# A change to a kernel

A Trainium2 kernel in raw Bass. Each change is traced through the code before it is run; then its result is given, and at the end why.

## The inputs

From the reference program:

~~~python
D_MODEL = 1024
BATCH = 1
SEQ = 1024
DEPTH = 1
N_MIXERS = 2
POOL_EXPAND = 2
D_POOL = POOL_EXPAND * D_MODEL
POOL_WINDOWS = (2, 4, 8, 16)
N_POOL_GROUPS = len(POOL_WINDOWS)
POOL_GROUP = D_POOL // N_POOL_GROUPS
HEAD_DIM = 64
N_HEADS = D_MODEL // HEAD_DIM
N_KV = 4
HPG = N_HEADS // N_KV
D_ATT = N_HEADS * HEAD_DIM
D_KV = N_KV * HEAD_DIM
N_BRANCH = 3
CMP_BLOCK = 32
CMP_STRIDE = 16
CMP_HIDDEN = 4 * HEAD_DIM
SEL_BLOCK = 64
SEL_TOPN = 8
WINDOW = 256
Q_BLOCK = 64
NSA_SPLITS = (D_ATT, D_KV, D_KV, D_KV, D_KV, D_KV, D_KV, D_ATT, N_BRANCH * N_HEADS)
NSA_VALUE_SLOTS = (2, 4, 6)
D_NSA_IN = sum(NSA_SPLITS)
N_POOL_LAYERS = (DEPTH + N_MIXERS - 1) // N_MIXERS
N_NSA_LAYERS = DEPTH // N_MIXERS
DN_ALPHA = (2.0 * DEPTH) ** 0.25
DN_BETA = (8.0 * DEPTH) ** -0.25
LN_EPS = 1e-5
NEG_INF = -1e30
FORCE_SCORE = 1e9
DEPTH_2 = 2
GRID_W = 64
CTX_LEN = 256
N_HEADS_2 = D_MODEL // HEAD_DIM
A_KV_HEADS = 4
A_GROUPS = N_HEADS_2 // A_KV_HEADS
A_WINDOW = 128
A_BLOCK = 128
def setup_inputs(seed=0):
    out = dict(first_inputs(seed))
    for name, value in second_inputs(seed + 1).items():
        if name != "x":
            out[name + "_2"] = value
    return out
def setup_inputs(seed=0):
    import zlib
    import numpy as np
    out = dict(_drawn_inputs(seed))
    spreads = {}
    factors = {'ln_b': 2.734,
     'pool_scale': 79.561,
     'b_ada_2': 8.0,
     'a_sink_2': 44.691,
     'b_rel_bias_2': 4.474,
     'ctx_2': 2.864}
    for name, (base, spread) in spreads.items():
        noise = np.random.default_rng([zlib.crc32(name.encode()), seed]).standard_normal(out[name].shape)
        drawn = base * np.exp(spread * noise) if base else spread * noise
        out[name] = __import__('jax').numpy.asarray(drawn.astype(out[name].dtype))
    for name, factor in factors.items():
        out[name] = (out[name] * factor).astype(out[name].dtype)
    return out
~~~

## The kernel

This version passes the check below. Parts that the changes do not touch are left out, as marked.

~~~python
from collections import namedtuple
from contextlib import ExitStack
import numpy as np
import concourse.bass as bass
from concourse import mybir
F32 = mybir.dt.float32
F32R = mybir.dt.float32r
ALU = mybir.AluOpType
ACT = mybir.ActivationFunctionType
P = 128
D = 1024
S = 1024
C = 256
TC = S + C
KT = D // P
HALF = 512
UNIT = KT * P
HD = 64
HEADS = 16
PAIRS = HEADS // 2
# ... lines 21 to 25 left out
NO_MAX = 3e38
SLOTS = 4
GROUPS = 4
WINDOWS = (2, 4, 8, 16)
PAD = 16
W_SLOTS = 3
L1_UNITS = 14
L1_CHUNKS = 8 * 2 + 2 * 4 + 4 * 4
ADA_UNITS = 48
# ... lines 35 to 37 left out
A_UNIT = GROUPS * L1_UNITS + 4
AO_UNIT = A_UNIT + 20
B_UNIT = AO_UNIT + OUT_UNITS[0]
BO_UNIT = B_UNIT + 4 * PAIRS
# ... lines 42 to 48 left out
LAT_CHUNKS = [(0, HALF), (HALF, HALF)]
ALL_CHUNKS = LAT_CHUNKS + [(S, C)]
MOD_ORDER = ((2, 0, 1), (0, 2, 1))
# ... lines 52 to 57 left out
GRID = 64
ROWS = S // GRID
KEY_COL = (0, 8, 24, 32)
COL_TYPE = (0, 1, 1, 2)
KEY_ROWS, KEY_COLS = 12, 32
LAT_KEYS = KEY_ROWS * KEY_COLS
KEYS = LAT_KEYS + C
KEY_TILES = KEYS // P
TAB_R, TAB_C = 23, 63
# ... lines 67 to 70 left out
TILES = (S // P + C // P, S // P)
TILE0 = (0, PAIRS * TILES[0])
# ... lines 73 to 75 left out
STAGED = PAIRS - 2
# ... lines 77 to 86 left out
def lay_out(layer, unit, index):
    turns = ([(0, 4), (4, 4), (8, 2)], [(0, 4), (4, 4), (8, 4), (12, 4), (16, 2)])[layer]
    stages = []
    for stage in PLANS[layer]:
        row = []
        for kind, pair in stage:
            if kind == "t":
                row += [Chunk(0, kind, pair, n, None, t0, tn, 0, tn) for n, (t0, tn) in enumerate(turns)]
            else:
                spans = LAT_CHUNKS if layer == 1 and kind in "qg" else ALL_CHUNKS
                row += [Chunk(0, kind, pair, n, unit, t0, tn, 0, KT) for n, (t0, tn) in enumerate(spans)]
# ... lines 98 to 113 stand in the diff
B_CHUNK = AO_CHUNK + len(AO_CHUNKS)
B_STAGES, BO_CHUNK = lay_out(1, B_UNIT, B_CHUNK)
# ... lines 116 to 121 stand in the diff
def residual_counts():
    place, count = {}, [0, 0]
    for groups in RES:
        for i, group in enumerate(groups):
            count[i % 2] += 16 * len(group)
            place.update((c.index, (i % 2, count[i % 2])) for c in group)
    return place
RES_PLACE = residual_counts()
CHUNKS = tuple({part: sorted((c for c in row if (c.kind, c.pair) == part), key=lambda c: c.n)
                for row, stage in zip(rows, plan) for part in stage} for rows, plan in zip(STAGES, PLANS))
# ... lines 132 to 148 left out
    for row in A_STAGES + B_STAGES + [AO_CHUNKS, BO_CHUNKS]:
# ... lines 150 to 153 left out
def in_parts(row, parts):
    cost = [(c, k, c.tn * 0.00134 if c.kind != "t" else 0.11) for c in row for k in range(c.steps)]
    total, past = sum(t for _, _, t in cost), 0.0
    cut = [[] for _ in range(parts)]
    for c, k, t in cost:
        part = cut[min(parts - 1, int((past + t / 2) / total * parts))]
        past += t
        if part and part[-1][0] is c:
            part[-1] = (c, part[-1][1], k + 1)
        else:
            part.append((c, k, k + 1))
    return cut
# ... lines 166 to 174 stand in the diff
    parts, last = PARTS[0][pair], TILES[0] - 1
    times = {}
    for n, part in enumerate(parts):
        for c in ended(part):
            if c.kind in "qk" and c.n == 1:
                times[c.kind, c.pair] = tuple(min(n + d, last) for d in (1, 3, 4))
    return times
def rope_count(n):
    return n + 1 if n < 2 else 2 * n
class Chain:
    def __init__(self, eng, sem):
        self.eng, self.sem, self.base = eng, sem, 0
    def __call__(self, ins):
        ins.then_inc(self.sem, 1)
        self.base += 1
        self.eng.wait_ge(self.sem, self.base)
def build(nc, a):
    ctx = ExitStack()
    sems = {}
    def sem(name):
        sems[name] = ctx.enter_context(nc.semaphore(name))
        return sems[name]
# ... lines 197 to 206 left out
        return nc.alloc_sbuf_tensor_at(name, shape, dt, offset=where)
    w_hi = sb("w_hi", [P, W_SLOTS, UNIT], F32R)
    w_lo_at = at[0]
    w_lo = sb("w_lo", [P, W_SLOTS, UNIT], F32R)
# ... lines 211 to 216 left out
    ada = sb("ada", [P, ADA_UNITS, 2])
# ... lines 218 to 252 left out
    u_hi = sb("u_hi", [P, KT, TC], F32R)
    u_lo_at = at[0]
    u_lo = sb("u_lo", [P, KT, TC], F32R)
# ... lines 256 to 260 left out
    g_row = sb("g_row", [P, D], offset=after_u + 40960)
    b_row = sb("b_row", [P, D], offset=after_u + 45056)
# ... lines 263 to 273 left out
    y_buf = (a_y, b_y)
    y_all = sb("y_all", [P, KT, TC], offset=u_lo_at)
# ... lines 276 to 298 left out
    early = (sb("early0", [P, 2, TC], offset=after_u), sb("early1", [P, 2, S], offset=bk0_at))
# ... lines 300 to 303 left out
    def bank(n, count=1):
        return psum[:, n * HALF:(n + count) * HALF]
# ... lines 306 to 308 left out
    ps_pt = [bank(4), bank(5)]
    ps_out = bank(3)[:, HALF - P:HALF]
    ps_rows = [bank(2 * n, 2) for n in range(ROW_SLOTS)]
    ps_back = bank(4, 2)
    c_silu = [bank(2 * who, 2) for who in range(2)]
    ada_products = bank(4, 2)
    residual = [nc.dram_tensor(f"residual{n}", [KT, P, TC if n == 0 else S], F32, kind="Internal").ap()
                for n in range(2)]
    staged = [nc.dram_tensor(f"staged{n}", [STAGED, P, TC if n == 0 else S], F32, kind="Internal").ap()
              for n in range(2)]
# ... lines 319 to 324 stand in the diff
    u_first = sem("u_first")
    x_hi_done, x_split, x_scaled, c_ready = sem("x_hi_done"), sem("x_split"), sem("x_scaled"), sem("c_ready")
    u_used, m_split, g_hi_done, g_split = sem("u_used"), sem("m_split"), sem("g_hi_done"), sem("g_split")
    ln_var, ln_rstd = sem("ln_var"), sem("ln_rstd")
    ln_turned, ln_scaled, ln_norm, ln_back, ln_stored = sem("ln_turned"), sem("ln_scaled"), sem("ln_norm"), sem("ln_back"), sem("ln_stored")
    par_ready = sem("par_ready")
    mod_done, mod_split = sem("mod_done"), sem("mod_split")
    res_ready, res_stored = sem("res_ready"), sem("res_stored")
    res_loaded = [sem("res_loaded0"), sem("res_loaded1")]
    early_loaded = sem("early_loaded")
    rope_loaded, mask_loaded, rows_loaded = sem("rope_loaded"), sem("mask_loaded"), sem("rows_loaded")
    rope_turned, rope_scaled = sem("rope_turned"), sem("rope_scaled")
    rope_added, rows_hi = sem("rope_added"), sem("rows_hi")
    q_split, k_split, b_hi_done = sem("q_split"), sem("k_split"), sem("b_hi_done")
    tab_loaded, bias_ready = sem("tab_loaded"), sem("bias_ready")
    score_done, logit_done, prob_done = sem("score_done"), sem("logit_done"), sem("prob_done")
    rec_done, prob_scaled = sem("rec_done"), sem("prob_scaled")
# ... lines 342 to 347 stand in the diff
    dve_step, pool_step = sem("dve_step"), sem("pool_step")
    block = ctx.enter_context(nc.Block())
    def start_at_one(eng, ready, value, signals):
        for s in signals:
            eng.wait_ge(ready, value).then_inc(s, 1)
    def after(eng, signal, count):
        return eng.wait_ge(signal, count + 1)
    def consumed(eng, c):
        after(eng, pj_free[c.index % 2], c.index // 2 + 1)
# ... lines 357 to 385 left out
        pair, t = divmod(g - TILE0[layer], TILES[layer])
# ... lines 387 to 392 left out
    def y_spans(layer):
        return ((ALL_CHUNKS[0], ALL_CHUNKS[2], ALL_CHUNKS[1]), LAT_CHUNKS)[layer]
    def mod_count(layer, ch):
        return len(MODS[0]) * layer + KT * (MOD_ORDER[layer].index(ch) + 1)
    def load_tab(sp, j, h):
        table = a["bias_tab"][bass.ds(2 * j + h, 1)]
        runs = bass.AP(tensor=table.tensor, offset=table.offset, ap=[[TAB_C, 8], [1, 16], [1, TAB_RUN]])
        sp.dma_start(tab[h][:, 0:TAB_RUN], runs).then_inc(tab_loaded, 16)
    @block.sync
    def _(sp):
# ... lines 403 to 408 stand in the diff
            after(sp, ada_done, n)
            sp.dma_start(w_ada[:, :], a["w_ada"][n]).then_inc(ada_loaded, 16)
        for k in range(KT):
            if k < W_SLOTS:
                load_unit(k)
            sp.dma_start(act_buf[:, k, 0:S], a["x_t"][:, k, :]).then_inc(x_loaded[k], 16)
        load_ada(0)
        for g in range(GROUPS):
            for u in range(L1_UNITS + (4 if g == GROUPS - 1 else 0)):
# ... lines 418 to 422 left out
                if g == GROUPS - 1 and u == 9:
                    sp.wait_ge(g_split, 8 * GROUPS)
                    sp.dma_start(act_buf[:, :, S:TC], a["ctx_t"]).then_inc(ctx_loaded, 16)
        for dst, src in ((rope_cos, "rope_cos"), (rope_sin, "rope_sin")):
            sp.dma_start(dst[:, :], a[src]).then_inc(rope_loaded, 16)
        load_unit(A_UNIT + 2)
        def store_residual(layer, n):
            t0, tn = ALL_CHUNKS[MOD_ORDER[layer][n]] if layer == 0 else LAT_CHUNKS[n]
            sp.wait_ge(res_ready, KT * (3 * layer + n + 1))
            sp.dma_start(residual[layer][:, :, t0:t0 + tn].rearrange("k p n -> p k n"), act_buf[:, :, t0:t0 + tn]).then_inc(res_stored, 16)
        def store_y(layer, pair):
# ... lines 434 to 444 stand in the diff
                sp.dma_start(early[layer][:, o, :], residual[layer][o]).then_inc(early_loaded, 16)
        def load_res(layer, i):
            for c in RES[layer][i]:
                sp.dma_start(res[:, i % 2, c.t0:c.t0 + c.tn], residual[layer][c.pair, :, c.t0:c.t0 + c.tn]).then_inc(
                    res_loaded[i % 2], 16)
        def store_out(i):
            sp.wait_ge(out_ready, i + 1)
            sp.dma_start(a["out"][i], out_tile[:, i % OUT_SLOTS, :]).then_inc(out_stored[i % OUT_SLOTS], 16)
        def store_last():
            i = S // P - 1
            for h in range(2):
                half = slice(h * HALF, (h + 1) * HALF)
                sp.wait_ge(last_ready, h + 1)
                sp.dma_start(a["out"][i, :, half], out_tile[:, i % OUT_SLOTS, half]).then_inc(out_stored[i % OUT_SLOTS], 16)
        def load_out(layer):
# ... lines 460 to 465 stand in the diff
                    load_unit(unit + W_SLOTS)
                if done >= 0 and done + 2 < len(RES[layer]):
                    for c in RES[layer][done]:
                        consumed(sp, c)
                    load_res(layer, done + 2)
                if layer == 1 and n >= KT + 2:
                    store_out(n - KT - 2)
        for n in range(3):
            store_residual(0, n)
        load_unit(A_UNIT + 3)
        sp.wait_ge(res_stored, 16 * 3)
        sp.dma_start(a_mask[:, :], a["a_mask"]).then_inc(mask_loaded, 16)
        for n in range(A_UNIT + 4, A_UNIT + 4 + 3):
# ... lines 479 to 490 stand in the diff
        store_residual(1, 0)
        load_unit(B_UNIT + W_SLOTS)
        store_residual(1, 1)
        for n in range(B_UNIT + 1, B_UNIT + 4):
            load_unit(n + W_SLOTS)
        for j in range(PAIRS - 1):
            n = B_UNIT + 4 * (j + 1) + W_SLOTS
            load_unit(n)
            load_unit(n + 1)
            sp.wait_ge(bias_ready, (j + 1) * (2 * B_BUILDS))
# ... lines 501 to 514 stand in the diff
        store_last()
        for s in range(OUT_SLOTS):
            sp.wait_ge(out_stored[s], 16 * (S // P // OUT_SLOTS + (s == OUT_SLOTS - 1)))
        sp.wait_ge(res_stored, 16 * 5)
        sp.wait_ge(y_stored, 16 * 2 * STAGED)
    @block.gpsimd
    def _(pool):
        step = Chain(pool, pool_step)
        def split(n):
            slot = n % W_SLOTS
            pool.wait_ge(w_loaded[slot], 16 * (n // W_SLOTS + 1))
            pool.tensor_copy(w_hi[:, slot, :], w_raw[:, slot, :]).then_inc(w_hi_done, 1)
            pool.wait_ge(w_hi_done, n + 1)
            pool.tensor_tensor(w_lo[:, slot, :], w_raw[:, slot, :], w_hi[:, slot, :].bitcast(F32),
                               ALU.subtract).then_inc(w_split, 1)
        def residuals(layer, ch):
            t0, tn = ALL_CHUNKS[ch]
            for k in range(KT):
                pool.wait_ge(mod_done, mod_count(layer, ch) - KT + k + 1)
                x = act_buf[:, k, t0:t0 + tn]
                if ch == 2:
                    ins = pool.tensor_scalar(x, x, ALPHA_2, None, ALU.mult)
                else:
                    ins = pool.tensor_scalar(x, x, par[:, 4 + 6 * layer, k:k + 1], par[:, 5 + 6 * layer, k:k + 1],
                                             ALU.mult, ALU.add)
                ins.then_inc(res_ready, 1)
# ... lines 541 to 557 left out
        split(A_UNIT + 1)
        root(0, 4)
        root(0, 5)
        split(A_UNIT + 2)
        root(0, 6)
        root(0, 7)
        def rope(kind, pair):
            n, raw = ROPES.index((kind, pair)), a_raw[kind, pair]
            pool.wait_ge(rope_turned, n + 1)
            pool.tensor_tensor(a_swap[:, :], a_swap[:, :], rope_sin[:, :], ALU.mult).then_inc(rope_scaled, 1)
# ... lines 568 to 582 stand in the diff
        pool.wait_ge(rope_loaded, 16 * 2)
        for j in range(PAIRS):
# ... lines 585 to 596 stand in the diff
        for n in range(AO_UNIT + W_SLOTS, AO_UNIT + KT + W_SLOTS):
            split(n)
        for i in range(6):
            root(1, i)
            split(AO_UNIT + KT + W_SLOTS + i)
        root(1, 6)
        root(1, 7)
        split(B_UNIT + 2)
# ... lines 605 to 607 left out
        def bias_tile(j, b):
            half, kind, slot = b // 3, b % 3, b % 2
# ... lines 610 to 612 left out
            for h in range(2):
                back, tile = LAST_BIAS_USE[b]
                pool.wait_ge(logit_done, (j - back) * B_STEPS + (STEP0[1] + 2 * tile + h + 1))
                src = tab[h][:, :].rearrange("p (r c) -> p r c", c=TAB_C)
                src = src[:, r0 - KEY_ROWS + 1:r0 + 1, c0 - KEY_COLS + 1:c0 + 1][:, ::-1, ::-1]
                dst = bias[:, h, slot, 0:LAT_KEYS].rearrange("p (r c) -> p r c", c=KEY_COLS)
# ... lines 619 to 621 left out
                pool.tensor_tensor(dst, dst, rm, ALU.add).then_inc(bias_ready, 1)
# ... lines 623 to 630 left out
        for j in range(PAIRS):
            n, more = B_UNIT + 4 * (j + 1), j + 1 < PAIRS
            bias_tile(j, 2)
            if more:
                split(n + W_SLOTS)
            if not more:
                split_y(1, 0, 1)
            bias_tile(j, 3)
            if not more:
                split_y(1, 2, 3, 4)
            bias_tile(j, 4)
            if more:
# ... lines 643 to 653 stand in the diff
            pool.tensor_tensor(out, out, b_row[:, :], ALU.add).then_inc(out_ready, 1)
        for n in range(BO_UNIT + W_SLOTS, BO_UNIT + KT + W_SLOTS):
            split(n)
        pool.wait_ge(rows_loaded, 16 * 2)
        root(2, 0)
        split(BO_UNIT + KT + W_SLOTS)
        root(2, 1)
        add_row(0)
        split(BO_UNIT + KT + W_SLOTS + 1)
# ... lines 663 to 666 left out
    def _(pe):
        def product(out, w, x, first, last):
            (wh, wl), (xh, xl) = w, x
            pe.matmul(out, wh, xh, start=first, stop=False)
            pe.matmul(out, wh, xl, start=False, stop=False)
            return pe.matmul(out, wl, xh, start=False, stop=last)
# ... lines 673 to 689 left out
        def dense(c, unit, w0, xs, kts, h, low=None):
            slot, out, t = unit % W_SLOTS, pj[c % 2], slice(h * HALF, (h + 1) * HALF)
            pe.wait_ge(w_split, unit + 1)
# ... lines 693 to 698 left out
            mm.then_inc(pj_done, 1)
        def as_loaded():
            order = [(n, k) for k0 in (0, 3) for n in range(2) for k in range(k0, k0 + 3)] + [(n, k) for k in (6, 7) for n in range(2)]
            for n, k in order:
# ... lines 703 to 705 left out
                for h in range(2):
# ... lines 707 to 709 left out
                    if k == KT - 1:
                        mm.then_inc(pj_done, 1)
        as_loaded()
        for g in range(GROUPS):
            unit = g * L1_UNITS
# ... lines 715 to 742 left out
        def work(layer, part):
            for c, lo, hi in part:
                out = pj[c.index % 2]
                if lo == 0:
                    after(pe, pj_free[c.index % 2], c.index // 2)
                    if c.unit is not None:
                        pe.wait_ge(w_split, c.unit + 1)
                if c.kind == "t":
                    rows = a_raw["v", c.pair] if layer == 0 else b_vt
                    if lo == 0:
                        for v in CHUNKS[layer]["v", c.pair]:
                            consumed(pe, v)
                    for t in range(c.t0 + lo, c.t0 + hi):
                        mm = pe.transpose(out[:, (t - c.t0) * P:(t - c.t0 + 1) * P], rows[:, t * P:(t + 1) * P], ident[:, :])
                else:
                    slot = c.unit % W_SLOTS
                    for n in range(lo, hi):
                        k = c.k0 + n
                        w = slice(k * P, (k + 1) * P)
                        mm = product(out[:, 0:c.tn], (w_hi[:, slot, w], w_lo[:, slot, w]),
                                     (u_hi[:, k, c.t0:c.t0 + c.tn], u_lo[:, k, c.t0:c.t0 + c.tn]), n == 0, n == c.steps - 1)
                if hi == c.steps:
                    mm.then_inc(pj_done, 1)
        def scores(layer, g):
# ... lines 767 to 776 left out
            if layer == 0:
                spans = [(c, n, lambda k, k0=k0, n=n: k[:, k0:k0 + n]) for c, k0, n in a_tile(t)[1]]
            else:
                spans = [(0, LAT_KEYS, lambda k: b_window(k[:, 0:S], t // 4, t % 4)), (LAT_KEYS, C, lambda k: k[:, S:TC])]
            for m, (q, k) in enumerate(((qh, kh), (qh, kl), (ql, kh))):
                for c, n, keys in spans:
                    for h in range(2):
                        r = slice(h * HD, (h + 1) * HD)
                        if m == 0 and h == 1 and c == KEYS - C and g >= 3:
                            pe.wait_ge(gated, g - 2)
# ... lines 787 to 813 left out
        def outputs(layer, g):
# ... lines 815 to 817 left out
            if g:
                pe.wait_ge(gated, g)
            pe.wait_ge(logit_done, min(s + 6, STEP0[layer] + 2 * PAIRS * TILES[layer]))
# ... lines 821 to 833 left out
        def project(layer, row, n, lo=0, hi=KT):
# ... lines 835 to 889 left out
            rest_of_start(1, 3)
        def attention(layer):
            first, end = TILE0[layer], TILE0[layer] + PAIRS * TILES[layer]
            for g in range(first, end):
                pair, t, _ = steps_of(layer, g)
                if g + 1 < end:
                    scores(layer, g + 1)
# ... lines 897 to 902 stand in the diff
                            pe.wait_ge(y_split_pool, len(below))
                        work(layer, [part])
                else:
                    work(layer, PARTS[layer][pair][t])
                if g > first:
                    outputs(layer, g - 1)
# ... lines 909 to 923 stand in the diff
            whole = [c for c in OUTS[layer] if c.kind == "o"]
            for i, c in enumerate(AGAIN[layer]):
                work(layer, [(c, 0, KT)])
                if i == 0:
                    for l in whole:
                        if l.pair == KT - 1 and l.n != 1:
                            consumed(pe, l)
# ... lines 931 to 948 left out
    def _(act):
# ... lines 950 to 953 left out
        for dst, src in loads:
            act.dma_start(dst, src).then_inc(const_loaded, 16)
        def wait_chunk(c):
            act.wait_ge(pj_done, c + 1)
# ... lines 958 to 965 left out
        for g in range(GROUPS):
            for i in range(4):
# ... lines 968 to 971 left out
                for h in range(2):
                    wait_chunk(l1_chunk(g, "u", i, h))
                    src, signal = (ps_first[h], u_first) if g == 0 and i == 1 else (pj[h], pj_free[h])
                    act.activation(u_pad[i % 2][:, PAD + h * HALF:PAD + (h + 1) * HALF], src, ACT.Copy).then_inc(signal, 1)
# ... lines 976 to 988 left out
        def modulate(layer, ch, *ks):
            t0, tn = ALL_CHUNKS[ch]
            q = 6 * layer + (2 if ch == 2 else 0)
            for k in ks:
# ... lines 993 to 998 left out
                act.activation(u_hi[:, k, t0:t0 + tn], x, ACT.Identity, scale=f, bias=o).then_inc(mod_done, 1)
# ... lines 1000 to 1013 left out
        def take(layer, c):
            span, src = slice(c.t0, c.t0 + c.tn), pj[c.index % 2][:, 0:c.tn]
            if c.kind in "tpo":
                return
            act.wait_ge(pj_done, c.index + 1)
            if c.kind == "g":
                y = y_buf[layer][c.pair % 2]
                if c.n == 0 and c.pair >= 2:
                    act.wait_ge(y_stored, 16 * (STAGED * layer + c.pair - 1))
                elif c.n == 0 and c.pair == 0:
                    act.wait_ge(res_stored, 16 * (3 + 2 * layer))
                act.activation(y[:, span], src, ACT.Tanh, scale=0.5).then_inc(gate_tanh, 1)
            elif layer == 0:
# ... lines 1027 to 1031 left out
                act.activation(raw[:, span], src, ACT.Copy, scale=Q_SCALE if c.kind == "q" else 1.0).then_inc(
                    pj_free[c.index % 2], 1)
            elif c.kind == "q":
                hi = bq[c.pair % 2][0]
                act.activation(hi[:, span].rearrange("p (b r c) -> p b r c", b=4, r=8),
                               src.rearrange("p (r b c) -> p b r c", b=4, r=8), ACT.Copy).then_inc(b_hi_done, 1)
            elif c.kind == "k":
                act.activation(bk[c.pair % 2][0][:, span], src, ACT.Copy, scale=Q_SCALE).then_inc(b_hi_done, 1)
            else:
                if c.n == 0 and c.pair == 1:
                    act.wait_ge(pj_done, CHUNKS[1]["t", 0][-1].index + 1)
                elif c.n == 0 and c.pair:
                    act.wait_ge(pt_done, STEP0[1] + 2 * ((c.pair - 2) * TILES[1] + V_TILE) + 18 // V_TURNS)
                if c.n < 2:
                    for cb in range(4):
                        dst = b_vt[:, cb * HALF + c.n * C:cb * HALF + (c.n + 1) * C].rearrange("p (r c) -> p r c", c=KEY_COLS)
                        ins = act.activation(dst, src.rearrange("p (r c) -> p r c", c=GRID)[
                            :, :, KEY_COL[cb]:KEY_COL[cb] + KEY_COLS], ACT.Copy)
                else:
                    ins = act.activation(b_vt[:, 16 * P:18 * P], src, ACT.Copy)
                ins.then_inc(pj_free[c.index % 2], 1)
# ... lines 1053 to 1125 left out
        def attention(layer):
            first, end = TILE0[layer], TILE0[layer] + PAIRS * TILES[layer]
            for g in range(first, end):
                pair, t, _ = steps_of(layer, g)
                more = g + 1 < end
# ... lines 1131 to 1179 left out
    def _(dve):
# ... lines 1181 to 1189 left out
        def window(g, i):
# ... lines 1191 to 1197 left out
            src, lo, sh = u, 0, 1
            for n in range(g + 1):
                dst = win[n % 2]
                lo += sh
                step(dve.tensor_tensor(dst[:, lo:PAD + S], src[:, lo:PAD + S], src[:, lo - sh:PAD + S - sh], ALU.add))
                src, sh = dst, 2 * sh
# ... lines 1204 to 1211 left out
        def modulation(n):
            dve.wait_ge(ada_loaded, 16 * (n + 1))
            dve.wait_ge(c_ready, 2)
            for who in range(2):
                ins = dve.tensor_tensor_reduce(ada_products, w_ada[:, :], c_silu[who], 1.0, b_ada[:, n:n + 1], ALU.mult, ALU.add,
# ... lines 1217 to 1290 left out
        def scales(n):
            s = n % ROW_SLOTS
            dve.wait_ge(ln_rstd, n + 1)
            dve.tensor_scalar(neg_mean[:, s:s + 1], mean_var[:, s, 0:1], rstd[:, s:s + 1], -1.0, ALU.mult,
                              ALU.mult).then_inc(ln_scaled, 1)
        def normalise(ln, i):
# ... lines 1297 to 1302 left out
            dve.tensor_scalar(by_halves(x_hat[:, n % 2, :]), from_halves(ps_rows[s]), mean_var[:, s, 0:1], rstd[:, s:s + 1], ALU.subtract,
                              ALU.mult).then_inc(ln_norm, 1)
        def low_part(layer, ch, *ks):
            t0, tn = ALL_CHUNKS[ch]
            for k in ks:
                n = mod_count(layer, ch) - KT + k
                dve.wait_ge(mod_done, n + 1)
                dve.tensor_tensor(u_lo[:, k, t0:t0 + tn], u_tmp[:, n % MOD_SLOTS, 0:tn], u_hi[:, k, t0:t0 + tn].bitcast(F32),
                                  ALU.subtract).then_inc(mod_split, 1)
        def normalise_last(i):
            n, place = LN0[2] + i, i % 2
            if i == 0:
                dve.wait_ge(rows_loaded, 16 * 2)
# ... lines 1316 to 1319 left out
            if i < S // P - 1:
                dve.tensor_tensor(out, x_hat[:, place, :], g_row[:, :], ALU.mult).then_inc(out_scaled, 1)
                return
            for h in range(2):
                half = slice(h * HALF, (h + 1) * HALF)
                step(dve.tensor_tensor(out[:, half], x_hat[:, place, half], g_row[:, half], ALU.mult))
                dve.tensor_tensor(out[:, half], out[:, half], b_row[:, half], ALU.add).then_inc(last_ready, 1)
# ... lines 1327 to 1336 left out
        def add_rope(kind, pair):
            raw = a_raw[kind, pair]
            dve.wait_ge(rope_scaled, rope_count(ROPES.index((kind, pair))))
            ins = dve.tensor_tensor(raw[:, 0:S], raw[:, 0:S], a_swap[:, :], ALU.add)
            if (kind, pair) in ROPES[:2]:
                ins.then_inc(rope_added, 1)
                dve.wait_ge(rope_added, ROPES.index((kind, pair)) + 1)
            else:
                step(ins)
        def low_rows(kind):
            raw, (hi, lo) = a_raw[kind, 0], (aq if kind == "q" else ak)[0]
            dve.wait_ge(rows_hi, "kq".index(kind) + 1)
            dve.tensor_tensor(lo[:, :], raw[:, :], hi[:, :].bitcast(F32), ALU.subtract).then_inc(
                q_split if kind == "q" else k_split, 1)
        def split_rows(kind, pair):
# ... lines 1352 to 1355 left out
            dve.tensor_tensor(lo[:, :], raw[:, :], hi[:, :].bitcast(F32), ALU.subtract).then_inc(
# ... lines 1357 to 1365 left out
        def take(layer, c):
            span, src, free = slice(c.t0, c.t0 + c.tn), pj[c.index % 2][:, 0:c.tn], pj_free[c.index % 2]
            if c.kind == "p":
                residual_sum(layer, c)
            elif c.kind == "t":
                dve.wait_ge(pj_done, c.index + 1)
# ... lines 1372 to 1374 left out
            elif c.kind == "g":
                dve.wait_ge(gate_tanh, GATE_COUNT[c.index])
                y = y_buf[layer][c.pair % 2][:, span]
                dve.scalar_tensor_tensor(y, y, 1.0, src, ALU.add, ALU.mult).then_inc(free, 1)
            elif layer == 1 and c.kind == "q":
                dve.wait_ge(b_hi_done, HI_COUNT[c.index])
                hi, lo = (x[:, span].rearrange("p (b r c) -> p b r c", b=4, r=8) for x in bq[c.pair % 2])
                dve.tensor_tensor(lo, src.rearrange("p (r b c) -> p b r c", b=4, r=8), hi.bitcast(F32),
                                  ALU.subtract).then_inc(free, 1)
            elif layer == 1 and c.kind == "k":
                dve.wait_ge(b_hi_done, HI_COUNT[c.index])
                hi, lo = (x[:, span] for x in bk[c.pair % 2])
                dve.scalar_tensor_tensor(lo, src, Q_SCALE, hi.bitcast(F32), ALU.mult, ALU.subtract).then_inc(free, 1)
        def logit(layer, g, h):
# ... lines 1389 to 1393 left out
            if layer == 0:
                start, m0 = sink_neg[:, 2 * pair + h:2 * pair + h + 1], a_tile(t)[3]
                add = a_mask[:, m0:m0 + KEYS - c0]
                if t < 2:
                    step(dve.tensor_copy(logits[n][:, KEYS + 1:KEYS + 2], start))
            else:
                b = 3 * (t // 4) + COL_TYPE[t % 4]
                start, add = NO_MAX, bias[:, h, b % 2, :]
                dve.wait_ge(bias_ready, pair * (2 * B_BUILDS) + (2 * b + h + 1))
            dve.wait_ge(score_done, s + 1)
            dve.tensor_tensor_reduce(logits[n][:, c0 + 1:KEYS + 1], ps_score[h][:, P + c0:P + KEYS], add, -1.0,
                                     start, ALU.add, ALU.min, neg_max[:, n:n + 1]).then_inc(logit_done, 1)
# ... lines 1406 to 1419 left out
                    "p (t d) -> p t d", d=HD))
            dve.tensor_copy(prob_t[:, g % 2, h, 0:n, HD:P], ps_pt[1][:, 0:n * HD].rearrange("p (t q) -> p t q", q=HD)).then_inc(pt_dve, 1)
        def gate_output(layer, g):
            pair, t, _ = steps_of(layer, g)
            consumed(dve, CHUNKS[layer]["g", pair][t // 4])
            dve.wait_ge(pv_done, g + 1)
            out, y = ps_out, y_tile(layer, y_buf[layer][pair % 2], t)
            if layer == 1:
# ... lines 1428 to 1437 stand in the diff
            for c in row[n:]:
                if c is last_gate:
                    dve.wait_ge(res_stored, 16 * (3 + 2 * layer))
                    if layer == 0:
                        dve.wait_ge(mask_loaded, 16)
                    for h in range(2):
                        logit(layer, TILE0[layer], h)
                    for h in range(2):
                        invert(TILE0[layer], h)
# ... lines 1447 to 1476 left out
        def attention(layer):
            first, end = TILE0[layer], TILE0[layer] + PAIRS * TILES[layer]
            for g in range(first, end):
                pair, t, _ = steps_of(layer, g)
                more = g + 1 < end
                if g > first:
                    take_probs(layer, g - 1, 1)
                if more:
                    logit(layer, g + 1, 0)
                take_probs(layer, g, 0)
                if more:
                    logit(layer, g + 1, 1)
                    invert(g + 1, 0)
                    invert(g + 1, 1)
                if pair == PAIRS - 1:
# ... lines 1492 to 1497 stand in the diff
                    take(layer, c)
                if g > first:
                    gate_output(layer, g - 1)
            take_probs(layer, end - 1, 1)
            gate_output(layer, end - 1)
            for n in range(len(y_spans(layer))):
                low_y(layer, KT - 1, n)
        def residual_sum(layer, c):
            o, span = c.pair, slice(c.t0, c.t0 + c.tn)
            add = out = early[layer][:, o % 2, span]
            if c.kind == "p":
                dve.wait_ge(early_loaded, 32 * (layer + 1))
            else:
                out = act_buf[:, o, span]
            if c.kind == "o":
# ... lines 1513 to 1524 stand in the diff
                    normalise(1, i - 1)
                if layer == 1 and i >= 2:
                    normalise_last(i - 2)
                if layer == 1 and i:
                    statistics(LN0[2] + i - 1)
                if layer == 0 and i == 5:
                    low_part(1, 0, 0, 1)
                residual_sum(layer, c)
# ... lines 1533 to 1568 left out
def weight_units(w_in, w_grp, w_out, a_in, a_out, b_in, b_out):
    units, span = [], np.arange(P)
    width = GROUPS * HALF
# ... lines 1572 to 1576 left out
    pairs = np.concatenate([pair_heads(jj) for jj in range(PAIRS)])
    for kind, n in (part for stage in A_PLAN for part in stage):
# ... lines 1579 to 1585 left out
    for kind, j in (part for stage in B_PLAN for part in stage):
# ... lines 1587 to 1598 left out
def shape_tables():
# ... lines 1600 to 1605 left out
    for half in range(2):
        first = np.clip(8 * half + rr - 4, 0, ROWS - 8)[:, None]
        key = 4 * half + np.arange(KEY_ROWS)
        row_mask[:, half] = np.where((key >= first) & (key < first + 8), 0, MASKED)
    col_mask = np.zeros((P, 3, KEY_COLS))
    for kind, cb in enumerate((0, 1, 3)):
        first = np.clip(cb * 16 + qq - 8, 0, GRID - 16)[:, None]
        key = KEY_COL[cb] + np.arange(KEY_COLS)
# ... lines 1614 to 1616 left out
    before, behind = (np.where(seen, 0, MASKED) for seen in (col[None] >= p[:, None], col[None] <= p[:, None]))
# ... lines 1618 to 1653 left out
~~~

## The check

Each version is built for the chip and then run in the instruction-level simulator with its race detector on. The run must end, and the outputs must be finite and agree with the reference within bounds. A version can fail by a data race, a semaphore race, a deadlock, NaN or inf, wrong values, a read of memory that it has not written, or a refusal by the build. The simulator fills memory that was never written with NaN and refuses most reads of bytes that still belong to an earlier tile.

## Change 1, to the kernel above

~~~diff
--- before.py
+++ after.py
@@ -98,16 +98,19 @@
                 unit += 1
         if not stages:
             row.sort(key=lambda c: STARTS[layer].index((c.kind, c.n)))
+        row.sort(key=lambda c: (c.kind, c.pair, c.n) == ("g", PAIRS - 1, 1))
         stages.append([c._replace(index=index + n) for n, c in enumerate(row)])
         index += len(row)
     return stages, index
 def out_chunks(layer, unit, index):
     early, first = ((0, 2), (0, 1))[layer], ((0, 2), (0,))[layer]
     row = [("p", o, n, o, 0, KT - 1) for o in range(2) for n in early] + [("o", 2, n, 2, 0, KT) for n in first]
-    row += [("r", o, n, o, KT - 1, 1) for o in range(2) for n in early] + [("o", 2, 1, 2, 0, KT)]
+    row += [("o", 2, 1, 2, 0, KT)]
     row += [("o", o, n, o, 0, KT) for o in range(3, KT) for n in first]
     row += [("o", o, 1, KT + i, 0, KT) for i, o in enumerate(OUT_AGAIN[layer])]
     return [Chunk(index + i, kind, o, n, unit + u, *ALL_CHUNKS[n], k0, steps) for i, (kind, o, n, u, k0, steps) in enumerate(row)]
+def last_steps(layer):
+    return [c._replace(index=4 * layer + i, kind="r", k0=KT - 1, steps=1) for i, c in enumerate(EARLY[layer])]
 A_CHUNK = GROUPS * L1_CHUNKS
 A_STAGES, AO_CHUNK = lay_out(0, A_UNIT, A_CHUNK)
 AO_CHUNKS = out_chunks(0, AO_UNIT, AO_CHUNK)
@@ -116,6 +119,8 @@
 BO_CHUNKS = out_chunks(1, BO_UNIT, BO_CHUNK)
 STAGES, OUTS = (A_STAGES, B_STAGES), (AO_CHUNKS, BO_CHUNKS)
 EARLY = tuple([c for c in row if c.kind == "p"] for row in OUTS)
+LAST = tuple(last_steps(layer) for layer in range(2))
+LAST_END = {c.unit: c.index + 1 for row in LAST for c in row}
 AGAIN = tuple(row[-len(again):] for row, again in zip(OUTS, OUT_AGAIN))
 RES = tuple([[c for c in row if c.kind == "o" and c.unit == u] for u in sorted({c.unit for c in row if c.kind == "o"})]
             for row in OUTS)
@@ -166,9 +171,15 @@
 def early_parts(layer):
     a0, a1, b0, b1 = EARLY[layer]
     third = OUTS[layer][4]
-    parts = [[], [], [], [(a0, 0, 3), (a1, 0, 3)], [(a0, 3, 5), (a1, 3, 5)], [(a0, 5, 7), (a1, 5, 7)]]
-    return parts + ([[(b0, 0, 5)], [(b0, 5, 7), (b1, 0, 7)], [(third, 0, 4)], [(third, 4, 7)]], [[(b0, 0, 7)], [(b1, 0, 7)]])[layer]
-PARTS = tuple([in_parts(row, TILES[layer]) for row in STAGES[layer][1:]] + [early_parts(layer)] for layer in range(2))
+    late = STAGES[layer][-1][-1]
+    parts = [[(late, 0, 3)], [(late, 3, 6)], [(late, 6, 8)]]
+    parts += [[(a0, 0, 3), (a1, 0, 3)], [(a0, 3, 5), (a1, 3, 5)], [(a0, 5, 7), (a1, 5, 7)]]
+    return parts + ([[(b0, 0, 5)], [(b0, 5, 7), (b1, 0, 7)], [(third, 0, 4)], [(third, 4, 7)]],
+                    [[(b0, 0, 4)], [(b0, 4, 7), (b1, 0, 7)]])[layer]
+PARTS = tuple([in_parts(row, TILES[layer]) for row in STAGES[layer][1:-1]] + [in_parts(STAGES[layer][-1][:-1], TILES[layer])]
+              + [early_parts(layer)] for layer in range(2))
+Y_FIRST = (((0, HALF), (S, C)), ((0, HALF),))
+Y_LOADS = (0, 16 * (len(Y_FIRST[0]) + 1))
 def ended(part):
     return [c for c, _, hi in part if hi == c.steps]
 def rope_times(pair):
@@ -319,6 +330,7 @@
     w_loaded = [sem(f"w_loaded{n}") for n in range(W_SLOTS)]
     w_hi_done, w_split = sem("w_hi_done"), sem("w_split")
     ada_loaded, ada_done = sem("ada_loaded"), sem("ada_done")
+    last_done = sem("last_done")
     pj_done, pj_free = sem("pj_done"), [sem("pj_free0"), sem("pj_free1")]
     const_loaded, ctx_loaded = sem("const_loaded"), sem("ctx_loaded")
     x_loaded = [sem(f"x_loaded{k}") for k in range(KT)]
@@ -342,6 +354,7 @@
     pt_done, pt_act, pt_dve = sem("pt_done"), sem("pt_act"), sem("pt_dve")
     pv_done, gate_tanh, gated = sem("pv_done"), sem("gate_tanh"), sem("gated")
     y_stored, y_loaded = sem("y_stored"), [sem(f"y_loaded{k}") for k in range(STAGED)]
+    y_late_hi, y_late = sem("y_late_hi"), sem("y_late")
     y_hi_done, y_split, y_split_pool = sem("y_hi_done"), sem("y_split"), sem("y_split_pool")
     out_scaled, out_ready, last_ready = sem("out_scaled"), sem("out_ready"), sem("last_ready")
     out_stored = [sem(f"out_stored{s}") for s in range(OUT_SLOTS)]
@@ -403,6 +416,8 @@
         def load_unit(n):
             if n >= W_SLOTS:
                 sp.wait_ge(pj_done, UNIT_END[n - W_SLOTS])
+            if n - W_SLOTS in LAST_END:
+                sp.wait_ge(last_done, LAST_END[n - W_SLOTS])
             slot = n % W_SLOTS
             sp.dma_start(w_raw[:, slot, :], a["weights"][UNIT_SRC[n]]).then_inc(w_loaded[slot], 16)
         def load_ada(n):
@@ -434,11 +449,12 @@
             sp.wait_ge(gated, TILE0[layer] + (pair + 1) * TILES[layer])
             buf = y_buf[layer][pair % 2]
             sp.dma_start(staged[layer][pair], buf[:, :]).then_inc(y_stored, 16)
-        def load_y(layer):
-            sp.wait_ge(pj_done, (AO_CHUNK, BO_CHUNK)[layer])
+        def load_y(layer, spans, chunks):
+            sp.wait_ge(pj_done, chunks)
             sp.wait_ge(y_stored, 16 * STAGED * (layer + 1))
             for k in range(STAGED):
-                sp.dma_start(y_all[:, k, 0:(TC, S)[layer]], staged[layer][k]).then_inc(y_loaded[k], 16)
+                for t0, tn in spans:
+                    sp.dma_start(y_all[:, k, t0:t0 + tn], staged[layer][k, :, t0:t0 + tn]).then_inc(y_loaded[k], 16)
         def load_early(layer):
             sp.wait_ge(logit_done, STEP0[layer] + 2 * (PAIRS - 1) * TILES[layer])
             for o in range(2):
@@ -460,6 +476,10 @@
             sp.wait_ge(logit_done, STEP0[layer] + 2 * PAIRS * TILES[layer])
             for n in range(2):
                 load_res(layer, n)
+            if layer == 1:
+                sp.wait_ge(gated, TILE0[1] + PAIRS * TILES[1])
+                for dst, src in ((g_row, "ln_g3"), (b_row, "ln_b3")):
+                    sp.dma_start(dst[:, :], bass.AP(tensor=a[src].tensor, offset=0, ap=[[0, P], [1, D]])).then_inc(rows_loaded, 16)
             for n in range(OUT_UNITS[layer]):
                 unit, done = (AO_UNIT, BO_UNIT)[layer] + n, n - 2
                 if unit + W_SLOTS < ALL_UNITS:
@@ -479,12 +499,14 @@
             load_unit(n)
         for j in range(PAIRS - 1):
             for kind, pair in A_PLAN[j + 1]:
-                if kind != "t":
+                if kind != "t" and (kind, pair) != ("g", PAIRS - 1):
                     load_unit(CHUNKS[0][kind, pair][0].unit + W_SLOTS)
             if j < STAGED:
                 store_y(0, j)
-        load_y(0)
+        load_y(0, Y_FIRST[0], AO_CHUNK - 1)
         load_early(0)
+        load_unit(AO_UNIT + 2)
+        load_y(0, LAT_CHUNKS[1:], AO_CHUNK)
         for h in range(2):
             load_tab(sp, 0, h)
         load_out(0)
@@ -501,14 +523,13 @@
             for h in range(2):
                 load_tab(sp, j + 1, h)
             load_unit(n + 2)
-            load_unit(n + 3)
             if j < STAGED:
+                load_unit(n + 3)
                 store_y(1, j)
-        load_y(1)
+        load_y(1, Y_FIRST[1], BO_CHUNK - 1)
         load_early(1)
-        sp.wait_ge(gated, TILE0[1] + PAIRS * TILES[1])
-        for dst, src in ((g_row, "ln_g3"), (b_row, "ln_b3")):
-            sp.dma_start(dst[:, :], bass.AP(tensor=a[src].tensor, offset=0, ap=[[0, P], [1, D]])).then_inc(rows_loaded, 16)
+        load_unit(BO_UNIT + 2)
+        load_y(1, LAT_CHUNKS[1:], BO_CHUNK)
         load_out(1)
         for i in range(3, S // P - 1):
             store_out(i)
@@ -568,15 +589,24 @@
             if pair:
                 pool.tensor_tensor(raw[:, 0:S], raw[:, 0:S], rope_cos[:, :], ALU.mult).then_inc(rope_scaled, 1)
         def split_y(layer, *pairs):
-            width = (TC, S)[layer]
             for k in pairs:
                 if k < STAGED:
-                    pool.wait_ge(y_loaded[k], 16 * (layer + 1))
-                    y = y_all[:, k, 0:width]
+                    pool.wait_ge(y_loaded[k], Y_LOADS[layer] + 16 * len(Y_FIRST[layer]))
                 else:
                     pool.wait_ge(gated, TILE0[layer] + (k + 1) * TILES[layer])
-                    y = y_buf[layer][k % 2][:, :]
-                pool.tensor_copy(u_hi[:, k, 0:width], y).then_inc(y_hi_done, 1)
+                    pool.wait_ge(pj_done, (AO_CHUNK, BO_CHUNK)[layer] - 1)
+                src = y_all[:, k, :] if k < STAGED else y_buf[layer][k % 2]
+                for t0, tn in Y_FIRST[layer]:
+                    ins = pool.tensor_copy(u_hi[:, k, t0:t0 + tn], src[:, t0:t0 + tn])
+                ins.then_inc(y_hi_done, 1)
+        def split_late(layer, *pairs):
+            for k in pairs:
+                if k < STAGED:
+                    pool.wait_ge(y_loaded[k], Y_LOADS[layer] + 16 * (len(Y_FIRST[layer]) + 1))
+                else:
+                    pool.wait_ge(pj_done, (AO_CHUNK, BO_CHUNK)[layer])
+                src = y_all[:, k, HALF:S] if k < STAGED else y_buf[layer][k % 2][:, HALF:S]
+                pool.tensor_copy(u_hi[:, k, HALF:S], src).then_inc(y_late_hi, 1)
         pool.wait_ge(par_ready, 2)
         for ch in MOD_ORDER[0]:
             residuals(0, ch)
@@ -585,12 +615,17 @@
             for kind, pair in A_PLAN[j]:
                 if kind in "qk":
                     rope(kind, pair)
-                if kind != "t":
+                if kind != "t" and (kind, pair) != ("g", PAIRS - 1):
                     split(CHUNKS[0][kind, pair][0].unit + W_SLOTS)
         split_y(0, *range(PAIRS - 1))
         for k in POOL_LOW[0]:
             pool.wait_ge(y_hi_done, k + 1)
-            pool.tensor_tensor(u_lo[:, k, :], y_all[:, k, :], u_hi[:, k, :].bitcast(F32), ALU.subtract).then_inc(y_split_pool, 1)
+            for t0, tn in Y_FIRST[0]:
+                ins = pool.tensor_tensor(u_lo[:, k, t0:t0 + tn], y_all[:, k, t0:t0 + tn], u_hi[:, k, t0:t0 + tn].bitcast(F32),
+                                         ALU.subtract)
+            ins.then_inc(y_split_pool, 1)
+        split(AO_UNIT + 2)
+        split_late(0, *range(KT - 1))
         pool.wait_ge(gated, TILE0[1])
         pool.memset(bias[:, :, :, LAT_KEYS:KEYS], 0.0).then_inc(pool_step, 1)
         step.base += 1
@@ -643,11 +678,16 @@
                 split(n + 1 + W_SLOTS)
             else:
                 split_y(1, 5, 6)
+                split_late(1, 0, 1, 2, 3)
             bias_tile(j, 5)
+            if not more:
+                split_late(1, 4, 5, 6)
+                split(BO_UNIT + 2)
             if more:
                 split(n + 2 + W_SLOTS)
                 first_bias(j + 1)
-                split(n + 3 + W_SLOTS)
+                if j + 2 < PAIRS:
+                    split(n + 3 + W_SLOTS)
         def add_row(t):
             pool.wait_ge(out_scaled, t + 1)
             out = out_tile[:, t % OUT_SLOTS, :]
@@ -897,6 +937,13 @@
                 turn_probs(layer, g, 0)
                 if pair == PAIRS - 1:
                     for part in PARTS[layer][pair][t]:
+                        if part[0].kind == "g":
+                            work(layer, [part])
+                            continue
+                        if part[0].n == 1:
+                            pe.wait_ge(y_late, (KT - 1) * layer + part[2])
+                            work(layer, [part])
+                            continue
                         below = [k for k in POOL_LOW[layer] if k < part[2]]
                         pe.wait_ge(y_split, LOW_COUNT[0] * layer + part[2] - len(below))
                         if below:
@@ -909,15 +956,27 @@
                 turn_probs(layer, g, 1)
             outputs(layer, end - 1)
         def last_pair_there(layer, c):
+            if c.t0 == HALF:
+                pe.wait_ge(y_late, (KT - 1) * (layer + 1))
             pe.wait_ge(y_split, LOW_COUNT[0] * layer + KT - len(POOL_LOW[layer]) + [t0 for t0, _ in y_spans(layer)].index(c.t0))
+        def last_step(layer, c):
+            last_pair_there(layer, c)
+            consumed(pe, EARLY[layer][c.index % 4])
+            slot, w = c.unit % W_SLOTS, slice(c.k0 * P, (c.k0 + 1) * P)
+            product(bank(c.index % 4)[:, 0:c.tn], (w_hi[:, slot, w], w_lo[:, slot, w]),
+                    (u_hi[:, c.k0, c.t0:c.t0 + c.tn], u_lo[:, c.k0, c.t0:c.t0 + c.tn]), True, True).then_inc(last_done, 1)
         def output_projection(layer):
             n = len(EARLY[layer])
             third = OUTS[layer][n:n + (2, 1)[layer]]
             for c in third[1 - layer:]:
                 work(layer, [(c, 0, KT - 1)])
+            for c in LAST[layer][:2]:
+                last_step(layer, c)
             for c in third:
                 last_pair_there(layer, c)
                 work(layer, [(c, KT - 1, KT)])
+            for c in LAST[layer][2:]:
+                last_step(layer, c)
             for c in OUTS[layer][n + len(third):-len(AGAIN[layer])]:
                 last_pair_there(layer, c)
                 work(layer, [(c, 0, c.steps)])
@@ -1428,10 +1487,15 @@
                 out = out.rearrange("p (r c) -> p r c", c=16)
             dve.scalar_tensor_tensor(y, out, 0.5, y, ALU.mult, ALU.mult).then_inc(gated, 1)
         def low_y(layer, k, n=0):
-            t0, tn = y_spans(layer)[n] if k == KT - 1 else (0, (TC, S)[layer])
             dve.wait_ge(y_hi_done, (KT - 1 + len(ALL_CHUNKS)) * layer + k + n + 1)
-            src = y_all[:, k, t0:t0 + tn] if k < STAGED else y_buf[layer][k % 2][:, t0:t0 + tn]
-            dve.tensor_tensor(u_lo[:, k, t0:t0 + tn], src, u_hi[:, k, t0:t0 + tn].bitcast(F32), ALU.subtract).then_inc(y_split, 1)
+            src = y_all[:, k, :] if k < STAGED else y_buf[layer][k % 2]
+            for t0, tn in Y_FIRST[layer] if k < KT - 1 else y_spans(layer)[n:n + 1]:
+                ins = dve.tensor_tensor(u_lo[:, k, t0:t0 + tn], src[:, t0:t0 + tn], u_hi[:, k, t0:t0 + tn].bitcast(F32), ALU.subtract)
+            ins.then_inc(y_split, 1)
+        def low_late(layer, k):
+            dve.wait_ge(y_late_hi, (KT - 1) * layer + k + 1)
+            src = y_all[:, k, HALF:S] if k < STAGED else y_buf[layer][k % 2][:, HALF:S]
+            dve.tensor_tensor(u_lo[:, k, HALF:S], src, u_hi[:, k, HALF:S].bitcast(F32), ALU.subtract).then_inc(y_late, 1)
         def rest_of_start(layer, n):
             row = STAGES[layer][0]
             last_gate = [c for c in row if c.kind == "g"][-1]
@@ -1492,6 +1556,9 @@
                     lows = ({1: (0,), 2: (2,), 3: (4,), 4: (6,)}, {1: (0,), 2: (1, 2), 3: (3, 4), 4: (5, 6)})[layer]
                     for k in lows.get(t, ()):
                         low_y(layer, k)
+                    late = ({5: (0,), 6: (1, 2), 7: (3, 4), 8: (5, 6)}, {5: (0, 1, 2, 3), 6: (4, 5, 6)})[layer]
+                    for k in late.get(t, ()):
+                        low_late(layer, k)
                 if layer == 0:
                     rope_due(pair, t)
                 for c in ended(PARTS[layer][pair][t]):
@@ -1513,12 +1580,20 @@
                 place, count = RES_PLACE[c.index]
                 dve.wait_ge(res_loaded[place], count)
                 add = res[:, place, span]
+            g = ada[:, 24 * layer + 16 + o, c.n // 2:c.n // 2 + 1]
+            if c.kind == "r":
+                dve.wait_ge(last_done, c.index + 1)
+                dve.scalar_tensor_tensor(out, bank(c.index % 4)[:, 0:c.tn], g, add, ALU.mult, ALU.add)
+                return
             dve.wait_ge(pj_done, c.index + 1)
-            g = ada[:, 24 * layer + 16 + o, c.n // 2:c.n // 2 + 1]
             dve.scalar_tensor_tensor(out, pj[c.index % 2][:, 0:c.tn], g, add, ALU.mult, ALU.add).then_inc(pj_free[c.index % 2], 1)
         def output_sums(layer):
             dve.wait_ge(y_split, sum(LOW_COUNT[:layer + 1]))
-            for c in OUTS[layer][len(EARLY[layer]):-len(AGAIN[layer])]:
+            n = len(EARLY[layer])
+            third = OUTS[layer][n:n + (2, 1)[layer]]
+            for c in LAST[layer][:2] + third + LAST[layer][2:]:
+                residual_sum(layer, c)
+            for c in OUTS[layer][n + len(third):-len(AGAIN[layer])]:
                 residual_sum(layer, c)
             for i, c in enumerate(AGAIN[layer]):
                 if layer == 0 and i:
~~~

### Trace

1. The diff, hunk by hunk.
   - `lay_out`: moves chunk ("g", 7, 1) to the end of its stage.
   - `out_chunks`: the four "r" chunks leave the row. `last_steps` rebuilds them with indices `4*layer+i`, `k0=7`, one step.
   - `LAST`, `LAST_END`: new tables.
   - `early_parts`, `PARTS`: t=0..2 of the last pair now run the late gate chunk. `Y_FIRST` and `Y_LOADS` are new.
   - Semaphores `last_done`, `y_late_hi`, `y_late` are new.
   - SP: `load_unit` waits on `last_done`. `load_y` is called twice per layer on `y_loaded[k]`. The g_row/b_row loads move into `load_out`. Some unit loads move.
   - Pool: `split_y` covers `Y_FIRST`, and `split_late` covers columns 512..1023. Splits move with the loads.
   - PE: branches for "g" and `n == 1`, plus `last_step` into banks 0..3.
   - DVE: `low_y` by spans, `low_late` at set values of t, the "r" branch of `residual_sum`, and a new order in `output_sums`.

2. Late gate chunk. `late = STAGES[layer][-1][-1]` is the chunk moved to the end, and its index is `AO_CHUNK - 1` or `BO_CHUNK - 1`. Its parts are (0,3), (3,6), (6,8), which cover all eight steps. At t=0..2 the branch `if part[0].kind == "g"` calls `work` with no y wait. The chunk reads the old u_hi/u_lo in columns 512..1023. Does anything overwrite them early? `y_all` sits at `offset=u_lo_at`, so a load lands on u_lo. The first `load_y` covers only `Y_FIRST`, and the second waits `pj_done` for `AO_CHUNK`, after this chunk. `split_late` for k<6 waits for that load, and for k=6 it waits `pj_done` directly. This closes.

3. `y_loaded` counts. Layer 0 has two DMAs per k for the first spans and one for the late span: waits at 32 and 48. Layer 1 starts at `Y_LOADS[1]` = 48 and waits at 64 and 80. Totals agree. Can the late DMA's increments help meet the wait at 32? The late load needs `pj_done` = AO_CHUNK, reached in PE's t=2. The DVE order visible in `attention` ties that at most to `low_y(0, 0)` at t=1, so only k=0 is known to be loaded. For k=1..5 no printed wait holds the third DMA until Pool has passed 32. The Trainium skill's page on DMA warns that two DMAs in flight on one semaphore can fill a count before the earlier one has landed. This stands as a possible semaphore race, depending on left-out lines 767 to 833 for further waits.

4. Early chunk order. `row = [("p", o, n, o, 0, KT - 1) for o in range(2) for n in early]` makes o the outer loop. Layer 0, `early = (0, 2)`: (0,0), (0,2), (1,0), (1,2). Layer 1, `early = (0, 1)`: (0,0), (0,1), (1,0), (1,1). `EARLY` filters without sorting. So in layer 1 `a1` is o=0, n=1, i.e. `ALL_CHUNKS[1]` = columns 512..1023, and `b0` is n=0.

5. Layer 0 waits in PE. No early chunk has n=1, so every early part takes the `y_split` path. At t=3 both parts end at step 3, and `lows` has supplied k=0 at t=1 and 2 at t=2, with the others through `POOL_LOW`. The values of `POOL_LOW` are left out, but the lows dictionary 0,2,4,6 agrees with Pool taking 1,3,5. `b0`, `b1` follow at t=6 and 7. Those columns are in `Y_FIRST[0]` = (0..511) and (1024..1279). This closes.

6. Layer 1 waits in PE. `parts[3]` = `[(a0, 0, 3), (a1, 0, 3)]`. For a0, n=0, the wait is `y_split`, supplied by `{1: (0,), 2: (1, 2), ...}`. For a1, n=1, the new branch runs `pe.wait_ge(y_late, (KT - 1) * layer + part[2])` = 7 + 3 = 10, at t=3. Who raises `y_late`? Only `low_late`. Layer 0 gives 1+2+2+2 = 7. Layer 1 gives none before t=5: `{5: (0, 1, 2, 3), 6: (4, 5, 6)}`. So the count is 7 when PE waits for 10.

7. Can DVE reach t=5 while PE stands in t=3? PE's iteration order is `scores(g+1)`, `turn_probs(g, 0)`, the parts, `outputs(g-1)`, `turn_probs(g, 1)`. Stopped at the part in t=3, PE has issued the scores of tile 4 and the first turn of tile 3. The second turn of tile 3 lies behind the wait. DVE at t=3 can do `logit(4)` and `take_probs(3, 0)`. At t=4 it needs `take_probs(3, 1)`, which copies what PE's `turn_probs(3, 1)` would write, and then `logit(5, 0)`, where `dve.wait_ge(score_done, s + 1)` needs `scores(5)` from PE's iteration 4. The explicit `score_done` wait alone suffices to hold DVE short of t=5.

8. Could another engine supply the count? Pool's `split_late` raises `y_late_hi`, not `y_late`. ACT has no change in the diff, and `y_late` is declared by the diff, so unchanged left-out lines cannot use it. The wait is plain `pe.wait_ge`, without the offset of `after`. The cycle is closed: PE t=3 waits for DVE t=5, DVE t=4 waits for PE t=4. It does not depend on timing.

9. Is the wait avoidable by order inside the iteration? The parts are a plain loop, a0 then a1, both ahead of the rest of iteration 3. PE runs its stream in order up to a semaphore wait, so scores for later tiles cannot pass it. The schedule of `low_late` would fit if n=1 belonged to b0 and b1 (t=6 and 7), but the comprehension in step 4 does not give that.

10. Remaining places. `LAST` indices are 0..3 and 4..7; DVE waits `last_done` at index+1, and PE issues `LAST[:2]`, third, `LAST[2:]`, the same order as DVE's list. In layer 0 that puts n=0 and n=2 first, which agrees with `y_spans`. `last_step` starts and stops its own group in banks 0..3, after all attention outputs issued; `ps_out` is in bank 3, read by `gate_output` on DVE, and the step waits for `y_split` from `low_y(layer, 7, n)`, issued after that read. These close. The g_row/b_row loads still follow `gated` at its last value and give `rows_loaded` 32.

11. Ranking. The `y_loaded` overlap in step 3 is met earlier in time but is only possible and rests partly on unseen waits. The cycle of steps 6 and 7 holds on every schedule. The forecast is a hang in the second layer's last pair, with PE waiting for `y_late` 10 at a count of 7.

Verdict before the run: it deadlocks (chance of passing: 4 in 100).

### Result

The version failed with a semaphore race.

~~~text
SemaphoreRace: SP (I-448) increments semaphore 170:y_loaded1 from 32 to 48 and is not ordered after Pool (I-1154)'s wait for it >= 32, which can be met by SP (I-430) (incremented it to 16), SP (I-431) (incremented it to 32) and also by SP (I-431) (incremented it to 32) and this update: on hardware the wait may pass after either.
~~~

## Trying a fix

Step 3 found it: I-448 is `y_loaded1`'s late DMA (32 to 48), I-430 and I-431 its first two, I-1154 `split_y`'s wait for 32. SP must await those two first. Steps 6 and 7's layer 1 cycle also stands: the early row needs `n` outermost.

~~~diff
--- before.py
+++ after.py
@@ -105,5 +105,5 @@
 def out_chunks(layer, unit, index):
     early, first = ((0, 2), (0, 1))[layer], ((0, 2), (0,))[layer]
-    row = [("p", o, n, o, 0, KT - 1) for o in range(2) for n in early] + [("o", 2, n, 2, 0, KT) for n in first]
+    row = [("p", o, n, o, 0, KT - 1) for n in early for o in range(2)] + [("o", 2, n, 2, 0, KT) for n in first]
     row += [("o", 2, 1, 2, 0, KT)]
     row += [("o", o, n, o, 0, KT) for o in range(3, KT) for n in first]
@@ -454,4 +454,6 @@
             sp.wait_ge(y_stored, 16 * STAGED * (layer + 1))
             for k in range(STAGED):
+                if chunks == (AO_CHUNK, BO_CHUNK)[layer]:
+                    sp.wait_ge(y_loaded[k], Y_LOADS[layer] + 16 * len(Y_FIRST[layer]))
                 for t0, tn in spans:
                     sp.dma_start(y_all[:, k, t0:t0 + tn], staged[layer][k, :, t0:t0 + tn]).then_inc(y_loaded[k], 16)
~~~

SP's waits at 32 and 64 order each late increment after the increments that `split_y` counts, and they await only DMAs already issued. With `n` outermost, layer 1's half at column 512 starts at t=6, where `y_late` 11 comes from DVE's t=5, and t=7 finds 14. The new risk is that both output units are needed at t=3, and that left-out `UNIT_END` lines or a further race depend on the row order. Chance of passing: 70 in 100.

The patched version passed the check.

The pass confirms that the added waits and the new row order together meet the check; neither hunk was tested alone, so the layer 1 cycle remains a reading of the code, and the patched version was not run on a chip. The patch cures the race. Each late load is now issued only after that k's early ones have landed. "SP must await" overstates: a semaphore of their own for late loads would do. Layer 0's row order changed without need.

## Why change 1 failed

For a wait for at least a count, an increment that it did not count is safe when ordered after the wait, or after the increments that the wait counted; here it was ordered after neither. The message names the missing order after Pool's wait, and says that this update together with I-431 can meet that wait, so it can stand in for I-430. The Trainium skill's DMA page gives the reason: with DMAs in flight on one semaphore, early engine completions fill the count. On a chip Pool could copy unlanded `y_all` columns, so harm is possible there; not run. Before the change each k had one load per layer, so no second load of that layer could fill the count.

The second fault, read from the code, has its own rule: a wait never ends when its count comes only from steps that lie behind it.

The trace in hindsight. Step 3 had the cause, with the right counts and the right k. Step 11 went wrong: it put the race second because it "is only possible and rests partly on unseen waits". It assumed that a race needs unlucky timing to fail the check. The checker reports a missing order whatever the timing. Step 3 was right to leave the left-out lines 767 to 833 open; the message shows that they hold no such order. The pair also lies in layer 0, ahead of the layer 1 wait that the trace ranked first.

The cycle on `y_late` follows from the printed order of `EARLY[1]`, but no run shows it. The patched version does not have it: its row puts `n` outermost, so layer 1's n = 1 chunks become `b0` and `b1`, after `low_late` begins.

To carry over. When a load is split into an early and a late DMA on one semaphore, check that the late one is issued after the consumer's wait for the early count, or after the early increments themselves have been awaited. If nothing orders it so, rank that as certain to be reported, ahead of a hang in a later layer.
